# A change to a kernel

A Trainium2 kernel in raw Bass. Each change is traced through the code before it is run; then its result is given, and at the end why.

## The inputs

From the reference program:

~~~python
D_MODEL = 1024
BATCH = 1
SEQ = 256
DEPTH = 1
EPS = 1e-6
CHUNK = 128
SSD_INNER = D_MODEL
SSD_HEADDIM = 64
SSD_HEADS = SSD_INNER // SSD_HEADDIM
SSD_GROUPS = 2
SSD_STATE = 128
SSD_CONV = 4
SSD_CONV_DIM = SSD_INNER + 2 * SSD_GROUPS * SSD_STATE
LRU_WIDTH = D_MODEL
LRU_BLOCKS = 4
LRU_BLOCK = LRU_WIDTH // LRU_BLOCKS
LRU_CONV = 4
LRU_C = 8.0
RET_HEADS = 4
RET_QK_DIM = D_MODEL // (2 * RET_HEADS)
RET_V_DIM = D_MODEL // RET_HEADS
RET_WIDTH = RET_HEADS * RET_V_DIM
ROPE_BASE = 10000.0
FFN_DIM = 3 * D_MODEL
FFN_CONV = 3
N_BRANCHES = 3
IN_SPLITS = (SSD_INNER, SSD_CONV_DIM, SSD_HEADS, LRU_WIDTH, LRU_WIDTH,
             RET_HEADS * RET_QK_DIM, RET_HEADS * RET_QK_DIM, RET_WIDTH, RET_WIDTH,
             N_BRANCHES * D_MODEL)
IN_PROJ_DIM = sum(IN_SPLITS)
DEPTH_2 = 2
CTX_LEN = 256
GRID_W = 64
CONV_W = D_MODEL // 4
CONV_K = 31
MLSTM_DH = 64
MLSTM_W = D_MODEL // 4
MLSTM_HEADS = MLSTM_W // MLSTM_DH
MLSTM_CHUNK = 64
DIFF_DH = 64
Q_BLOCK = 128
def setup_inputs(seed=0):
    out = dict(first_inputs(seed))
    for name, value in second_inputs(seed + 1).items():
        if name != "x":
            out[name + "_2"] = value
    return out
def setup_inputs(seed=0):
    import zlib
    import numpy as np
    out = dict(_drawn_inputs(seed))
    spreads = {}
    factors = {'ssd_conv_b': 3.247,
     'ssd_norm': 4.365,
     'lru_b_a': 8.0,
     'lru_b_i': 8.0,
     'norm_ffn': 3.254,
     'ffn_conv_b': 4.229,
     'norm1_g_2': 5.349,
     'norm2_g_2': 4.538,
     'conv_b_2': 7.593,
     'conv_ln_g_2': 8.0,
     'conv_ln_b_2': 8.0,
     'mlstm_norm_g_2': 8.0,
     'diff_norm_g_2': 7.104,
     'final_g_2': 2.966}
    for name, (base, spread) in spreads.items():
        noise = np.random.default_rng([zlib.crc32(name.encode()), seed]).standard_normal(out[name].shape)
        drawn = base * np.exp(spread * noise) if base else spread * noise
        out[name] = jnp.asarray(drawn.astype(out[name].dtype))
    for name, factor in factors.items():
        out[name] = (out[name] * factor).astype(out[name].dtype)
    return out
~~~

## The kernel

This version passes the check below. Parts that the changes do not touch are left out, as marked.

~~~python
import math
from contextlib import ExitStack
import numpy as np
import concourse.bass as bass
from concourse import mybir
F32 = mybir.dt.float32
F32R = mybir.dt.float32r
U32 = mybir.dt.uint32
ALU = mybir.AluOpType
ACT = mybir.ActivationFunctionType
AX = mybir.AxisListType
P = 128
D = 1024
KT = D // P
# ... lines 15 to 22 left out
RET_H = 4
LRU_O = 8
ML_H, ML_D = 4, 64
DF_H = 4
CONV_K = 31
PEER_H, TOPK, NK = 8, 16, 128
LAYERS = 2
# ... lines 30 to 46 left out
SMALL, N_SMALL = small_columns()
# ... lines 48 to 60 left out
def shape_tables():
# ... lines 62 to 97 left out
    gamma = np.log(1.0 - np.exp2(-5.0 - np.arange(RET_H)))
# ... lines 99 to 126 left out
def build(nc, x, smalls, consts, mix_tables, tables, axial, w_in1, w_lru, w_br, w_o1, w_f1, w_f2, ada, w_in2,
          w_out2, w_q2, keys2, peer_u, peer_v, out):
    ctx = ExitStack()
    with ctx:
        def sb(name, shape):
            return ctx.enter_context(nc.sbuf_tensor(name, shape, F32))
# ... lines 133 to 138 left out
        H, H_r = pair_of("H", [P, KT, 2, T])
# ... lines 140 to 144 left out
        MODS = sb("MODS", [P, LAYERS, 48, 2])
        cond = H[:, 2, 0, :].rearrange("p (a b) -> p a b", b=32)
        arena_at = (nc.sbuf_base + 31) // 32 * 32
        arena = sb("arena", [P, n_arena])
        bank = [ctx.enter_context(nc.psum_tensor(f"bank{i}", [P, 512], F32)) for i in range(8)]
        w_ready = [ctx.enter_context(nc.semaphore(f"w_ready{i}")) for i in range(NS)]
        blocks_done = ctx.enter_context(nc.semaphore("blocks_done"))
# ... lines 152 to 154 left out
        def sm(name):
            o, n = SMALL[name]
            return SM[:, o:o + n]
        def mx(name):
            o, n = MIX[name]
            return MT[:, o:o + n]
        ident = cc("ident")
# ... lines 162 to 176 stand in the diff
                order += [(peer_u[l], i) for i in range(NK)]
                order += [(peer_v[l], i) for i in range(NK)]
        issued = [0]
        used = [0]
        def stream(sp, count):
            end = min(used[0] + count + NS, len(order))
            n = issued[0]
            while n < end:
                w, i = order[n]
                run = 1
                while n + run < end and order[n + run][0] is w and order[n + run][1] == i + run:
                    run += 1
                if n >= NS and run >= 4 * NS:
                    times = run // NS
                    with sp.Fori(0, times) as it:
                        for u in range(NS):
                            sp.wait_ge(blocks_done, it * NS + (n + u - NS + 1))
                            sp.dma_start(ring[:, (n + u) % NS, :], w[it * NS + (i + u)]).then_inc(w_ready[(n + u) % NS], 16)
                    n += times * NS
                else:
                    if n >= NS:
                        sp.wait_ge(blocks_done, n - NS + 1)
                    sp.dma_start(ring[:, n % NS, :], w[i]).then_inc(w_ready[n % NS], 16)
                    n += 1
            issued[0] = n
        def arrived(pe, n, it=None):
            value = 16 * (n // NS + 1)
            pe.wait_ge(w_ready[n % NS], value if it is None else it * 16 + value)
        def col(n, kt, width=P):
            return ring[:, n % NS, kt * width:(kt + 1) * width]
        def product(pe, n, out_ap, rhs, it=None):
# ... lines 208 to 210 left out
            mm.then_inc(blocks_done, 1)
        def high(act, n0, m, a_hi):
            arrived(act, n0 + m)
            if m >= NH:
                act.wait_ge(blocks_done, n0 + m - NH + 1)
            act.activation(ring_hi[:, m % NH, :], ring[:, (n0 + m) % NS, :], ACT.Copy).then_inc(a_hi, 1)
# ... lines 217 to 221 left out
        def product3(pe, n0, m, lows, o, x_hi, x_lo):
# ... lines 223 to 229 left out
            mm.then_inc(blocks_done, 1)
        def turn(pe, k, rows_, o, kept, turned):
            pe.wait_ge(kept, k + 1)
            for j in range(4):
                mm = pe.matmul(o[:, 8 * k + 2 * j:8 * k + 2 * j + 2], rows_[:, k % 2, j * P:(j + 1) * P], cc("gather"),
                               start=True, stop=True)
            mm.then_inc(turned, 1)
        def modulate(pe, n, k, acc, rows_, o, kept, turned):
            if k >= len(acc):
                pe.wait_ge(kept, k - len(acc) + 1)
            for g in range(4):
                arrived(pe, n + g)
                for e in range(2):
                    q = 2 * (g % 2) + e
# ... lines 244 to 250 stand in the diff
            if k >= 2:
                eng.wait_ge(turned, k - 1)
            dst, src = rows_[:, k % 2, :], acc[k % len(acc)][:, :]
            copy = eng.activation(dst, src, ACT.Copy) if eng is nc.scalar else eng.tensor_copy(dst, src)
            copy.then_inc(kept, 1)
        def keep_modulation(dve, l, o, first, count):
            dve.tensor_tensor(MODS[:, l, first:first + count, :], o[:, 0:2 * count].rearrange("p (a b) -> p a b", b=2),
                              sm(f"ada_b{l}")[:, first:first + count].unsqueeze(2).to_broadcast([P, count, 2]), ALU.add)
# ... lines 259 to 274 left out
        def rms_phase(jobs, parts=None):
            with Phase("squares", "sums", "inverse", "roots", "v_chain", "normed", "shifted", "highs") as (
                    block, squares, sums, inverse, roots, v_chain, normed, shifted, highs):
# ... lines 278 to 281 left out
                def _(sp):
                    stream(sp, 0)
                @block.scalar
                def _(act):
# ... lines 286 to 290 left out
                    for j in range(len(jobs)):
                        act.wait_ge(inverse, j + 1)
                        act.activation(rs[:, j % 2, :], rs[:, j % 2, :], ACT.Sqrt).then_inc(roots, 1)
                        if parts is not None:
                            for kt in range(KT):
                                act.wait_ge(normed if jobs[j][3] is None else shifted, KT * j + kt + 1)
                                act.activation(parts(j, kt)[0], jobs[j][1](kt), ACT.Copy).then_inc(highs, 1)
# ... lines 298 to 306 left out
                def _(dve):
                    link = linker(dve, v_chain)
# ... lines 309 to 342 left out
        def column(name, first=0):
# ... lines 344 to 375 left out
        n0 = used[0]
        with Phase("tables_in", "by_act", "by_dve", "a_chain", "v_chain", "dt_soft", "a_hi", "p_lo") as (
# ... lines 378 to 395 left out
            def _(dve):
                link = linker(dve, v_chain)
                link(dve.memset(one_row, 1.0))
                dve.wait_ge(blocks_done, n0 + 1)
                dve.tensor_scalar(dtT, bank[0][0:SSD_H, 0:T], sm("dt_bias")[0:SSD_H], None, ALU.add).then_inc(by_dve, 1)
                for b in range(1, 21):
                    _, dst, i = kinds[b]
                    w, bias, nb = (("ssd_conv_w", "ssd_conv_b", 12) if dst is xbc else ("lru_conv_w", "lru_conv_b", 8))
                    y, ps = dst[:, i, :], bank[b % 4]
                    dve.wait_ge(blocks_done, n0 + b + 1)
# ... lines 406 to 418 left out
            def _(act):
# ... lines 420 to 426 left out
                act.activation(acsT, acsT, ACT.Ln, bias=1.0).then_inc(dt_soft, 1)
                for b in range(85):
# ... lines 429 to 433 left out
                    if evac[b] == "act":
                        act.wait_ge(blocks_done, n0 + b + 1)
# ... lines 436 to 446 left out
        ada_rows = H[:, 0:2, :, :].rearrange("p k s t -> p k (s t)")
        n0 = used[0]
        with Phase("v_pad", "a_cond", "small_t", "xs_t", "cb_ps", "bc_ps", "y_ps", "yt_ps", "v_small", "v_xs", "v_cb", "v_seg",
# ... lines 450 to 456 left out
            def _(pe):
# ... lines 458 to 479 left out
                for h in range(SSD_H):
                    if h + 1 < SSD_H:
                        broadcast(h + 1)
                    if h == 0:
                        pe.wait_ge(v_cb, 2)
                        pe.wait_ge(a_cond, 1)
# ... lines 486 to 506 left out
            def _(act):
                act.wait_ge(v_pad, 1)
                act.activation(cond[:, :, 0:2], sm("cond").rearrange("p (a b) -> p a b", b=2), ACT.Silu).then_inc(a_cond, 1)
                for h in range(SSD_H):
                    if 2 <= h < 14:
                        keep_row(act, n0 + 4 * (h - 2), h - 2, [bank[5]], ada_rows, kept, turned)
# ... lines 513 to 515 left out
                for t in range(TT):
                    for c in range(2):
                        act.activation(y_tok[:, t, c * 512:(c + 1) * 512], bank[2 * t + c][:, :],
                                       ACT.Copy).then_inc(a_ytok, 1)
            @block.vector
            def _(dve):
                link = linker(dve, v_chain)
                dve.memset(cond, 0.0).then_inc(v_pad, 1)
# ... lines 524 to 528 left out
                for t in range(TT):
                    dve.wait_ge(xs_t, t + 1)
                    for c in range(2):
                        dve.tensor_tensor(
                            xs_tok[:, t, c * 512:(c + 1) * 512].rearrange("p (h e) -> p h e", e=SSD_P),
                            bank[2 * t + c][:, :].rearrange("p (h e) -> p h e", e=SSD_P),
                            dt_tok[:, t, c * 8:(c + 1) * 8].unsqueeze(2).to_broadcast([P, 8, SSD_P]),
# ... lines 536 to 554 left out
                for b in range(8):
                    dve.wait_ge(yt_ps, b + 1)
                    dve.scalar_tensor_tensor(xbc[:, b, :], xbc[:, b, :], sm("ssd_d")[:, b:b + 1],
                                             bank[4 + 3 * (b % 2)][:, 0:T], ALU.mult, ALU.add).then_inc(v_y, 1)
                dve.wait_ge(turned, 12)
                keep_modulation(dve, 0, bank[6], 0, 48)
                dve.wait_ge(v_y, 8)
                dve.tensor_tensor(xbc[:, 0:8, :], xbc[:, 0:8, :], z_gate, ALU.mult)
        used[0] += 48
        y_ssd = xbc
        A.at = mixer_mark
        rms_phase([(lambda kt: xbc[:, kt, :], lambda kt: xbc[:, kt, :], column("ssd_norm"), None)])
        A.at = mixer_mark
        r_g = A.take(8, T)
        i_g = A.take(8, T)
# ... lines 570 to 587 stand in the diff
                    if o >= 4:
                        pe.wait_ge(a_gates, 2 * (o - 3))
                    for w in range(2):
                        for k in range(2):
                            c = ((o % 4) * 2 + k) * P
                            mm = pe.matmul(bank[o % 4][:, w * T:(w + 1) * T], ring[:, (first + w) % NS, c:c + P],
                                           xl_conv[:, o // 2 * 2 + k, :], start=(k == 0), stop=(k == 1))
                        if o % 4 == 3:
# ... lines 596 to 605 stand in the diff
                lam = sm("lru_lambda")
                link(act.activation(sp_l[:, 0, :], lam, ACT.Abs))
                link(act.activation(sp_l[:, 0, :], sp_l[:, 0, :], ACT.Exp, scale=-1.0))
# ... lines 609 to 615 stand in the diff
                                   bias=sm("lru_b_a")[:, o:o + 1]).then_inc(a_gates, 1)
                    act.activation(i_g[:, o, :], bank[o % 4][:, T:2 * T], ACT.Sigmoid,
                                   bias=sm("lru_b_i")[:, o:o + 1]).then_inc(a_gates, 1)
# ... lines 619 to 625 left out
                for o in range(LRU_O):
                    act.wait_ge(v_u2, o + 1)
                    act.activation(u_t[:, o, :], u_t[:, o, :], ACT.Sqrt).then_inc(a_sqrt, 1)
            @block.vector
            def _(dve):
                link = linker(dve, v_chain)
                dve.wait_ge(a_sp, 1)
                link(dve.tensor_scalar(sp_l[:, 1, :], sm("lru_lambda"), -1.0, 0.0, ALU.mult, ALU.max))
# ... lines 634 to 663 stand in the diff
        tmp = A.take(2, T)
        sc = A.take(2, 384)
# ... lines 666 to 682 stand in the diff
                    if n >= 2:
                        pe.wait_ge(v_rot, n - 1)
                    pe.matmul(bank[n % 2][:, 0:T], mx("rot"), q, start=True, stop=True).then_inc(rot_ps, 1)
                for b in range(8):
                    if b >= 2:
                        pe.wait_ge(a_vt, b - 1)
                    for t in range(TT):
                        mm = pe.transpose(bank[2 + b % 2][:, t * P:(t + 1) * P], v_ret[:, b, t * P:(t + 1) * P], ident)
# ... lines 691 to 701 left out
                for h in range(RET_H):
                    if h + 1 < RET_H:
# ... lines 704 to 707 left out
                    for e in range(2):
                        v = slice((2 * h + e) * P, (2 * h + e + 1) * P)
                        o = bank[h % 2][:, e * T:(e + 1) * T]
# ... lines 711 to 719 stand in the diff
                        pe.wait_ge(v_inv, h - 1)
                    for e in range(2):
                        mm = pe.matmul(bank[4 + h % 2][:, 0:T], ones[:, :], ysq[:, h % 2, e, :], start=(e == 0),
                                       stop=(e == 1))
                    mm.then_inc(norm_ps, 1)
            @block.scalar
            def _(act):
                for b in range(8):
                    act.wait_ge(vt_ps, b + 1)
                    act.activation(v_tok[:, :, b * P:(b + 1) * P],
                                   bank[2 + b % 2][:, 0:T].rearrange("p (t c) -> p t c", t=TT), ACT.Copy).then_inc(a_vt, 1)
                for h in range(RET_H):
                    act.wait_ge(y_ps, h + 1)
                    act.activation(y_ret[:, 2 * h:2 * h + 2, :],
                                   bank[h % 2][:, :].rearrange("p (t c) -> p t c", t=2), ACT.Copy).then_inc(a_y, 1)
                    if h >= 2:
                        act.wait_ge(norm_ps, h - 1)
                    act.wait_ge(a_y, h + 1)
                    act.activation(ysq[:, h % 2, :, :], y_ret[:, 2 * h:2 * h + 2, :], ACT.Square).then_inc(a_sq, 1)
                for h in range(RET_H):
                    act.wait_ge(v_inv, h + 1)
                    act.activation(rs_r[:, h, :], rs_r[:, h, :], ACT.Sqrt).then_inc(a_root, 1)
            @block.vector
            def _(dve):
                link = linker(dve, v_chain)
                for n, (q, name) in enumerate(qk):
                    dve.wait_ge(rot_ps, n + 1)
                    dve.tensor_tensor(tmp[:, n % 2, :], bank[n % 2][:, 0:T], table(name + "_sin"), ALU.mult).then_inc(v_rot, 1)
# ... lines 748 to 765 stand in the diff
                    dve.reciprocal(rs_r[:, h, :], rs_r[:, h, :]).then_inc(v_inv, 1)
                for h in range(RET_H):
                    dve.wait_ge(a_root, h + 1)
# ... lines 769 to 777 stand in the diff
            tm = A.take(T)
            branches = [y_ret, y_lru, y_ssd]
            @block.sync
            def _(sp):
                stream(sp, 24)
# ... lines 783 to 788 left out
            def _(dve):
                link = linker(dve, v_chain)
                for b in range(24):
                    br, d = 2 - b // 8, b % 8
                    dve.wait_ge(blocks_done, n0 + b + 1)
# ... lines 794 to 800 left out
        used[0] += 24
        def residual(n, rhs, gain=None, streams=(1,), kgroups=1):
            n0 = used[0]
            both = len(streams) == 2
            width = 512 if both else T
            with Phase("by_dve") as (block, by_dve):
                @block.sync
                def _(sp):
                    stream(sp, n * kgroups)
                @block.tensor
                def _(pe):
                    for d in range(n):
                        if d >= 4:
                            pe.wait_ge(by_dve, (d - 3) * len(streams))
                        for g in range(kgroups):
# ... lines 816 to 820 left out
                            mm.then_inc(blocks_done, 1)
                @block.vector
                def _(dve):
                    for d in range(n):
                        dve.wait_ge(blocks_done, n0 + (d + 1) * kgroups)
                        for j, s in enumerate(streams):
                            ps = bank[d % 4][:, j * T:(j + 1) * T]
                            if gain is None:
# ... lines 829 to 832 left out
            used[0] += n * kgroups
# ... lines 834 to 837 left out
        n0 = used[0]
        with Phase("v_conv", "a_gelu", "by_dve", "v_chain", "a_hi", "p_lo") as (
                block, v_conv, a_gelu, by_dve, v_chain, a_hi, p_lo):
# ... lines 841 to 865 left out
            def _(dve):
                link = linker(dve, v_chain)
                def up(i):
                    dve.wait_ge(a_gelu, i + 1)
                    dve.wait_ge(blocks_done, n0 + 2 * i + 2)
                    dve.tensor_tensor(f[:, i, :], f[:, i, :], bank[(2 * i + 1) % 6][:, 0:T], ALU.mult).then_inc(by_dve, 1)
                for i in range(FFN_T):
                    y, ps = f[:, i, :], bank[2 * i % 6]
                    w = sm("ffn_conv_w")
                    dve.wait_ge(blocks_done, n0 + 2 * i + 1)
# ... lines 876 to 888 left out
        for l in range(LAYERS):
            last = l == LAYERS - 1
# ... lines 891 to 947 left out
            with Phase("by_act", "by_dve", "padded", "tables_in", "v_tap", "a_hi", "p_lo") as (
# ... lines 949 to 968 left out
                def _(act):
                    for m in range(NH):
                        high(act, n0, m, a_hi)
                    for b, (f, dst, i) in enumerate(kinds):
                        if evac[b] == "act":
                            act.wait_ge(blocks_done, n0 + b + 1)
                            act.activation(dst[:, i, first_of(b):], bank[b % 6][:, first_of(b):], f,
                                           scale=ML_D ** -0.5 if dst is mk else 1.0).then_inc(by_act, 1)
# ... lines 977 to 979 left out
                def _(dve):
                    gb = sm(f"gate_b{l}")
                    dve.wait_ge(blocks_done, n0 + 1)
# ... lines 983 to 985 left out
                    for i in range(2):
                        dve.wait_ge(by_act, i + 1)
                        dve.wait_ge(blocks_done, n0 + 4 + i)
# ... lines 989 to 993 left out
                    for k in range(CONV_K):
                        for i in range(2):
# ... lines 996 to 998 left out
                            if k == 0:
                                dve.tensor_scalar(y, src, tap, sm(f"conv_b{l}")[:, i:i + 1], ALU.mult, ALU.add).then_inc(v_tap, 1)
# ... lines 1001 to 1007 left out
            with Phase("mean_ps", "v_cent", "a_csq", "var_ps", "v_inv", "a_root", "v_norm", "v_chain") as (
# ... lines 1009 to 1013 left out
                def _(dve):
# ... lines 1015 to 1021 left out
                    dve.reciprocal(crs[:, t0:], crs[:, t0:]).then_inc(v_inv, 1)
                    dve.wait_ge(a_root, 1)
# ... lines 1024 to 1036 left out
                def _(act):
# ... lines 1038 to 1040 left out
                    act.wait_ge(v_inv, 1)
                    act.activation(crs[:, t0:], crs[:, t0:], ACT.Sqrt).then_inc(a_root, 1)
# ... lines 1043 to 1071 left out
            with Phase("zeroed", "a_soft", "v_lf", "v_state", "a_en", "tok_ps", "v_tok", "vt_ps", "v_vt", "bc_ps",
# ... lines 1073 to 1086 left out
                def _(act):
# ... lines 1088 to 1090 left out
                    act.activation(Lt, Lt, ACT.Ln, bias=1.0).then_inc(a_soft, 1)
# ... lines 1092 to 1103 left out
                    act.activation(ms, ms, ACT.Sqrt).then_inc(a_root, 1)
# ... lines 1105 to 1148 left out
                def _(dve):
# ... lines 1150 to 1173 left out
                    for h in range(ML_H):
# ... lines 1175 to 1198 left out
                        for d in range(2):
# ... lines 1200 to 1207 left out
                            rb = rec[:, d, a:4].unsqueeze(2).to_broadcast([P, nt, ML_D])
# ... lines 1209 to 1226 left out
                    dve.wait_ge(a_root, 1)
                    dve.tensor_tensor(hv, hv, mv_.unsqueeze(2).to_broadcast([P, 4 * nt, ML_D]), ALU.mult).then_inc(v_hn, 1)
                    for b in range(2):
                        dve.wait_ge(ht_ps, b + 1)
                        dve.scalar_tensor_tensor(mix[:, 2 + b, t0:], bank[b][:, t0:], sm(f"ml_norm{l}"), mo[:, b, t0:],
                                                 ALU.mult, ALU.mult)
            A.at = conv_mark
            dv_tok = A.take(4, 4 * P)
            tmp = A.take(2, T)
            E = A.take(2, 2, 2 * T)
            pT = A.take(2, 2 * T)
            stats = A.take(2, 8)
            yd = A.take(DF_H, 2 * T)
            drs = A.take(2, 2 * T)
# ... lines 1241 to 1256 stand in the diff
                        if n >= 2:
                            pe.wait_ge(v_rot, n - 1)
                        pe.matmul(bank[n % 2][:, 0:T], mx("rot"), q, start=True, stop=True).then_inc(rot_ps, 1)
                    for b in range(4):
                        if b >= 2:
                            pe.wait_ge(a_vt, b - 1)
                        for tt in range(4):
                            mm = pe.transpose(bank[2 + b % 2][:, tt * P:(tt + 1) * P], dv[:, b, tt * P:(tt + 1) * P], ident)
                        mm.then_inc(vt_ps, 1)
                    pe.wait_ge(v_p_rot, 8)
                    pe.wait_ge(a_vt, 4)
                    def scores(n):
                        h, qt = items[n]
                        if n >= 2:
                            pe.wait_ge(a_exp, 2 * (n - 1))
                        nk = keys_of(qt)
                        for s in range(2):
                            r = slice(64 * s, 64 * s + 64)
                            mm = pe.matmul(bank[2 * (n % 2) + s][:, 0:nk], dq[r, h, qt * P:(qt + 1) * P], dk[r, h, 0:nk],
                                           start=True, stop=True)
                        mm.then_inc(sc_ps, 1)
                    scores(0)
                    for n, (h, qt) in enumerate(items):
                        if n + 1 < len(items):
# ... lines 1281 to 1290 stand in the diff
                            pe.wait_ge(v_o, n - 1)
# ... lines 1292 to 1298 stand in the diff
                            pe.wait_ge(v_inv, h - 1)
                        pe.matmul(bank[h % 2][:, t0:], ones[:, :], E[:, h % 2, 1, t0:], start=True,
                                  stop=True).then_inc(norm_ps, 1)
                @block.scalar
                def _(act):
                    for b in range(4):
                        act.wait_ge(vt_ps, b + 1)
                        act.activation(dv_tok[:, :, b * P:(b + 1) * P],
                                       bank[2 + b % 2][:, :].rearrange("p (t c) -> p t c", t=4), ACT.Copy).then_inc(a_vt, 1)
                    def softmax(n):
                        nk = keys_of(items[n][1])
                        act.wait_ge(v_max, n + 1)
                        for s in range(2):
# ... lines 1312 to 1324 stand in the diff
                            act.wait_ge(norm_ps, h - 1)
                        act.activation(E[:, h % 2, 1, t0:], yd[:, h, t0:], ACT.Square).then_inc(a_sq, 1)
                    for h in range(DF_H):
                        act.wait_ge(v_inv, h + 1)
                        act.activation(drs[:, h % 2, t0:], drs[:, h % 2, t0:], ACT.Sqrt).then_inc(a_root, 1)
# ... lines 1330 to 1335 stand in the diff
                        dve.tensor_tensor(tmp[:, n % 2, :], bank[n % 2][:, 0:T], ax_t[:, 1, :], ALU.mult).then_inc(v_rot, 1)
                        link(dve.tensor_tensor(q, q, ax_t[:, 0, :], ALU.mult))
                        dve.wait_ge(v_rot, n + 1)
                        dve.tensor_tensor(q, q, tmp[:, n % 2, :], ALU.add).then_inc(v_p_rot, 1)
                    dve.tensor_scalar(dg, sm(f"df_norm{l}"), 1.0 - lam_init, None, ALU.mult)
                    def maxima(n):
                        nk = keys_of(items[n][1])
                        st = stats[:, n % 2, :]
                        dve.wait_ge(sc_ps, n + 1)
                        for s in range(2):
                            w = dve.tensor_reduce(st[:, 4 + s:5 + s], bank[2 * (n % 2) + s][:, 0:nk], AX.X, ALU.max)
                        link(w)
                        dve.tensor_scalar(st[:, 0:2], st[:, 4:6], -0.125, None, ALU.mult).then_inc(v_max, 1)
                    def keep(n):
                        h, qt = items[n]
                        dve.wait_ge(o_ps, n + 1)
                        dve.tensor_copy(yd[:, h, qt * P:(qt + 1) * P], bank[6 + n % 2][:, 0:P]).then_inc(v_o, 1)
                    maxima(0)
                    for n, (h, qt) in enumerate(items):
                        nk = keys_of(qt)
                        st = stats[:, n % 2, :]
                        dve.wait_ge(a_exp, 2 * (n + 1))
                        link(dve.reciprocal(st[:, 6:8], st[:, 2:4]))
                        dve.tensor_tensor(st[:, 7:8], st[:, 7:8], nlam, ALU.mult).then_inc(v_chain2, 1)
                        link(dve.tensor_scalar(E[:, n % 2, 0, 0:nk], E[:, n % 2, 0, 0:nk], st[:, 6:7], None, ALU.mult))
                        dve.wait_ge(v_chain2, n + 1)
                        dve.scalar_tensor_tensor(E[:, n % 2, 0, 0:nk], E[:, n % 2, 1, 0:nk], st[:, 7:8],
                                                 E[:, n % 2, 0, 0:nk], ALU.mult, ALU.add).then_inc(v_p, 1)
                        if n + 1 < len(items):
                            maxima(n + 1)
# ... lines 1366 to 1371 stand in the diff
                        dve.reciprocal(drs[:, h % 2, t0:], drs[:, h % 2, t0:]).then_inc(v_inv, 1)
# ... lines 1373 to 1378 stand in the diff
            rms_phase(norm_jobs(gain2, 24, streams))
            R = [A.take(3, T) for _ in streams]
            peer_mark = A.at
# ... lines 1382 to 1386 left out
            n0 = used[0]
            with Phase("by_act", "keys_in") as (block, by_act, keys_in):
                @block.sync
                def _(sp):
                    sp.dma_start(KK.rearrange("p a b -> p (a b)"), keys2[l]).then_inc(keys_in, 16)
                    stream(sp, 8)
                    sp.wait_ge(keys_in, 16)
                @block.tensor
                def _(pe):
                    for b in range(8):
                        if b >= 4:
                            pe.wait_ge(by_act, b - 3)
                        product(pe, n0 + b, bank[b % 4][:, t0:],
                                lambda kt: H[:, kt, t0 // T:, :].rearrange("p s t -> p (s t)"))
                @block.scalar
                def _(act):
                    for b in range(8):
                        act.wait_ge(blocks_done, n0 + b + 1)
                        act.activation(qT[:, b, t0:], bank[b % 4][:, t0:], ACT.Copy).then_inc(by_act, 1)
            used[0] += 8
# ... lines 1407 to 1422 left out
            for j, s in enumerate(streams):
                routing = route if j == 0 else []
                n0 = used[0]
                x_hi_, x_lo_ = H_r[:, :, 1 - s, :], H_r[:, :, s, :]
                with Phase("spilled", "x_hi", "x_lo", "s_ps", "a_s", "v_read", "v_diff", "a_e", "v_found", "t_ps", "a_t",
                           "v_chain", "a_hi", "p_lo", "a_gelu") as (
                        block, spilled, x_hi, x_lo, s_ps, a_s, v_read, v_diff, a_e, v_found, t_ps, a_t, v_chain, a_hi, p_lo,
# ... lines 1430 to 1432 left out
                    def _(sp):
                        if routing and not last:
                            sp.dma_start(spill, H[:, :, 1, :]).then_inc(spilled, 16)
                        stream(sp, NK)
                        if routing and not last:
                            sp.wait_ge(spilled, 16)
                    @block.gpsimd
                    def _(pool):
# ... lines 1441 to 1444 left out
                        def low(m, it=None):
                            pool.wait_ge(a_hi, m + 1 if it is None else it * 12 + (m + 1))
# ... lines 1447 to 1455 left out
                    def _(pe):
# ... lines 1457 to 1470 left out
                        def up(c, it=None, first=False):
                            pe.wait_ge(p_lo, c + 1 if it is None else it * 12 + (c + 1))
                            if not first:
                                pe.wait_ge(a_gelu, c - 3 if it is None else it * 12 + (c - 3))
# ... lines 1475 to 1480 left out
                            mm.then_inc(blocks_done, 1)
# ... lines 1482 to 1503 left out
                    def _(act):
                        if routing and not last:
                            act.wait_ge(spilled, 16)
                        for kt in range(KT):
                            act.activation(x_hi_[:, kt, :], H[:, kt, s, :], ACT.Copy).then_inc(x_hi, 1)
                        def high(m, it=None):
                            arrived(act, n0 + m, None if it is None else it * 3)
                            if m >= NH:
                                act.wait_ge(blocks_done, (n0 + m - NH + 1) if it is None else it * 12 + (n0 + m - NH + 1))
                            act.activation(ring_hi[:, m % NH, :], ring[:, (n0 + m) % NS, :], ACT.Copy).then_inc(a_hi, 1)
                        def gelu(c, it=None):
                            act.wait_ge(blocks_done, (n0 + c + 1) if it is None else it * 12 + (n0 + c + 1))
                            row = S[:, c, :] if it is None else S[:, bass.ds(it * 12 + c, 1), :].rearrange("p a t -> p (a t)")
                            act.activation(row, bank[4 + c % 4][:, 0:T], ACT.Gelu).then_inc(a_gelu, 1)
                        for n, tt in enumerate(routing):
                            for b in range(4):
                                act.wait_ge(s_ps, 2 * n + b % 2 + 1)
                                act.activation(SC[n][:, 8 * (b % 2) + b // 2:8 * (b % 2) + 8:2, :],
                                               bank[b][:, :].rearrange("p (h n) -> p h n", h=4), ACT.Copy).then_inc(a_s, 1)
# ... lines 1523 to 1531 left out
                        def keep_found(n):
# ... lines 1533 to 1535 left out
                            act.activation(dst[:, :, (tt % 2) * P:(tt % 2 + 1) * P],
                                           bank[0][:, 0:384].rearrange("p (a b) -> p a b", a=3), ACT.Copy).then_inc(a_t, 1)
# ... lines 1538 to 1625 left out
                with Phase("v_neg", "v_hot", "a_gap", "a_hot", "p_hot", "g_ps", "v_g") as (
                        block, v_neg, v_hot, a_gap, a_hot, p_hot, g_ps, v_g):
                    groups = T // 4
# ... lines 1629 to 1641 left out
                    def _(act):
                        act.wait_ge(v_neg, 2)
                        def hot_rows(g, q, it=0):
                            if g >= 4:
                                act.wait_ge(g_ps, it * 4 + (g - 3))
                            for u in (2, 3):
                                act.activation(gap[:, 2 * q + u - 2, :], cc("iota"), ACT.Abs,
                                               bias=neg[:, 0, bass.ds(it * 16 + (4 * g + u), 1)]).then_inc(a_gap, 1)
                            act.wait_ge(a_gap, it * 8 + (2 * g + 2))
                            for u in (2, 3):
                                t = it * 16 + (4 * g + u)
                                act.activation(hotA[:, 4 * q + u, :], gap[:, 2 * q + u - 2, :], ACT.Relu,
                                               bias=wts[:, bass.ds(t, 1)], scale=neg[:, 1, bass.ds(t, 1)]).then_inc(a_hot, 1)
# ... lines 1655 to 1705 left out
                with Phase("back", "a_hi", "v_lo", "v_whi", "v_w") as (block, back, a_hi, v_lo, v_whi, v_w):
                    @block.sync
                    def _(sp):
                        if s == 0:
                            sp.dma_start(H[:, :, 1, :], spill).then_inc(back, 16)
# ... lines 1711 to 1714 left out
                    def _(act):
                        def high(m, it=None):
                            arrived(act, n0 + m, None if it is None else it * 3)
                            if m >= NH or it is not None:
                                act.wait_ge(blocks_done, (n0 + m - NH + 1) if it is None else it * 12 + (n0 + m - NH + 1))
                            act.activation(ring_hi[:, m % NH, :], ring[:, (n0 + m) % NS, :], ACT.Copy).then_inc(a_hi, 1)
# ... lines 1721 to 1728 left out
                    def _(dve):
                        def low(m, it=None):
                            dve.wait_ge(a_hi, m + 1 if it is None else it * 12 + (m + 1))
# ... lines 1732 to 1734 left out
                        def split(c, it=None, first=False):
                            if not first:
                                dve.wait_ge(blocks_done, (n0 + c - 1) if it is None else it * 12 + (n0 + c - 1))
                            w = S[:, c, :] if it is None else S[:, bass.ds(it * 12 + c, 1), :].rearrange("p a t -> p (a t)")
                            dve.tensor_copy(W_hi[:, c % 2, :], w).then_inc(v_whi, 1)
                            dve.wait_ge(v_whi, c + 1 if it is None else it * 12 + (c + 1))
# ... lines 1741 to 1753 left out
                    def _(pe):
                        def down(c, it=None, start=False, stop=False):
                            pe.wait_ge(v_lo, c + 1 if it is None else it * 12 + (c + 1))
                            pe.wait_ge(v_w, c + 1 if it is None else it * 12 + (c + 1))
# ... lines 1758 to 1767 left out
                            mm.then_inc(blocks_done, 1)
# ... lines 1769 to 1777 left out
                with Phase("a_y", "t_ps", "v_x") as (block, a_y, t_ps, v_x):
# ... lines 1779 to 1782 left out
                    def _(act):
                        for c in range(2):
                            for t in range(TT):
                                act.activation(y_tok[:, t, c * 512:(c + 1) * 512], bank[2 * t + c][:, :],
                                               ACT.Copy).then_inc(a_y, 1)
# ... lines 1788 to 1804 left out
        with Phase("stored") as (block, stored):
            @block.sync
            def _(sp):
                sp.dma_start(out, H[:, :, 1, :]).then_inc(stored, 16)
# ... lines 1809 to 1819 left out
def lay_out(i):
    z = np.zeros
    sm = z((P, N_SMALL), np.float32)
# ... lines 1823 to 1859 left out
    for l in range(LAYERS):
# ... lines 1861 to 1880 left out
        order = [w[:, 256:512], w[:, 0:256], w[:, 1280:1536], w[:, 512:1280], w[:, 1552:3088]]
# ... lines 1882 to 1905 left out
~~~

## The check

Each version is built for the chip and then run in the instruction-level simulator with its race detector on. The run must end, and the outputs must be finite and agree with the reference within bounds. A version can fail by a data race, a semaphore race, a deadlock, NaN or inf, wrong values, a read of memory that it has not written, or a refusal by the build. The simulator fills memory that was never written with NaN and refuses most reads of bytes that still belong to an earlier tile.

## Change 1, to the kernel above

~~~diff
--- before.py
+++ after.py
@@ -162,15 +162,15 @@
         order = []
         order += [(w_in1, i) for i in range(85)]
         order += [(ada[0], i) for i in range(48)]
-        order += [(w_lru, i) for i in (0, 1)] + [(ada[1], i) for i in range(12)]
-        order += [(w_lru, i) for i in (2, 3)] + [(ada[1], i) for i in range(12, 24)]
-        order += [(ada[1], i) for i in range(24, 48)]
+        order += [(w_lru, i) for i in range(4)]
         order += [(w_br, i) for i in range(24)]
         order += [(w_o1, i) for i in range(8)]
         order += [(w_f1, i) for i in range(48)]
         order += [(w_f2, i) for i in range(24)]
         for l in range(LAYERS):
             order += [(w_in2[l], i) for i in range(25)]
+            if l == 0:
+                order += [(ada[1], i) for i in range(48)]
             order += [(w_out2[l], i) for i in range(8)]
             order += [(w_q2[l], i) for i in range(8)]
             for _ in range(2 if l == 0 else 1):
@@ -244,7 +244,7 @@
                     mm = pe.matmul(acc[k % len(acc)][32 * q:32 * q + 32, :], cond[:, 2 * g + e, :],
                                    ring[:, (n + g) % NS, e * 512:(e + 1) * 512], start=(g < 2), stop=(g >= 2))
                 mm.then_inc(blocks_done, 1)
-            if k:
+            if k and o is not None:
                 turn(pe, k - 1, rows_, o, kept, turned)
         def keep_row(eng, n, k, acc, rows_, kept, turned):
             eng.wait_ge(blocks_done, n + 4)
@@ -570,18 +570,17 @@
         sp_l = A.take(3, 8)
         n0 = used[0]
         with Phase("v_c", "a_lam", "v_r", "a_r", "a_sp", "v_sp", "gates_ps", "a_gates", "a_exp", "v_u2",
-                   "a_sqrt", "v_u", "v_scan", "a_chain", "v_chain", "kept", "turned") as (
+                   "a_sqrt", "v_u", "v_scan", "a_chain", "v_chain") as (
                 block, v_c, a_lam, v_r, a_r, a_sp, v_sp, gates_ps, a_gates, a_exp, v_u2, a_sqrt, v_u, v_scan,
-                a_chain, v_chain, kept, turned):
+                a_chain, v_chain):
             u_t = A.take(8, T)
-            ada_rows = H[:, 0:2, :, :].rearrange("p k s t -> p k (s t)")
             @block.sync
             def _(sp):
-                stream(sp, 28)
+                stream(sp, 4)
             @block.tensor
             def _(pe):
                 for o in range(LRU_O):
-                    first = n0 + o // 4 * 14
+                    first = n0 + o // 4 * 2
                     if o % 4 == 0:
                         arrived(pe, first)
                         arrived(pe, first + 1)
@@ -596,10 +595,6 @@
                             mm.then_inc(blocks_done, 1)
                     if o % 4 != 3:
                         mm.then_inc(gates_ps, 1)
-                    else:
-                        for k in range(3):
-                            modulate(pe, first + 2 + 4 * k, o // 4 * 3 + k, [bank[5], bank[7]], ada_rows, bank[6], kept, turned)
-                turn(pe, 5, ada_rows, bank[6], kept, turned)
             @block.scalar
             def _(act):
                 link = linker(act, a_chain)
@@ -609,7 +604,7 @@
                 act.activation(sp_l[:, 0, :], sp_l[:, 0, :], ACT.Ln, bias=1.0).then_inc(a_sp, 1)
                 for o in range(LRU_O):
                     if o % 4 == 3:
-                        act.wait_ge(blocks_done, n0 + o // 4 * 14 + 2)
+                        act.wait_ge(blocks_done, n0 + o // 4 * 2 + 2)
                     else:
                         act.wait_ge(gates_ps, o + 1 - o // 4)
                     act.activation(r_g[:, o, :], bank[o % 4][:, 0:T], ACT.Sigmoid,
@@ -634,30 +629,21 @@
                 link(dve.tensor_tensor(sp_l[:, 0, :], sp_l[:, 1, :], sp_l[:, 0, :], ALU.add))
                 dve.tensor_scalar(sp_l[:, 1, :], sp_l[:, 0, :], 8.0, None, ALU.mult)
                 dve.tensor_scalar(sp_l[:, 2, :], sp_l[:, 0, :], -8.0, None, ALU.mult).then_inc(v_sp, 1)
-                def keep(k):
-                    keep_row(dve, n0 + k // 3 * 14 + 2 + k % 3 * 4, k, [bank[5], bank[7]], ada_rows, kept, turned)
-                for k in range(3):
-                    keep(k)
                 dve.wait_ge(a_gates, 16)
                 link(dve.tensor_tensor(i_g, i_g, xl_conv, ALU.mult))
-                keep(3)
                 for o in range(LRU_O):
                     dve.wait_ge(a_exp, o + 1)
                     a, u, xo = r_g[:, o, :], u_t[:, o, :], xl_conv[:, o, :]
                     link(dve.tensor_tensor(xo, a, a, ALU.mult))
                     link(dve.scalar_tensor_tensor(u, xo, 1.0, u, ALU.add, ALU.mult))
                     dve.tensor_scalar(u, u, 1e-34, None, ALU.max).then_inc(v_u2, 1)
-                keep(4)
                 for o in range(LRU_O):
                     dve.wait_ge(a_sqrt, o + 1)
                     a, u = r_g[:, o, :], u_t[:, o, :]
                     link(dve.tensor_tensor(u, u, i_g[:, o, :], ALU.mult))
                     link(dve.tensor_tensor_scan(u, a, u, 0.0, ALU.mult, ALU.add))
                     dve.tensor_tensor(xl_conv[:, o, :], u, y_gate[:, o, :], ALU.mult)
-                keep(5)
-                dve.wait_ge(turned, 6)
-                keep_modulation(dve, 1, bank[6], 0, 24)
-        used[0] += 28
+        used[0] += 4
         y_lru = xl_conv
         A.at = mixer_mark
         v_tok = A.take(TT, D)
@@ -666,17 +652,15 @@
         y_ret = A.take(8, T)
         ysq = A.take(2, 2, T)
         rs_r = A.take(RET_H, T)
-        ada_rows = H[:, 0:2, :, :].rearrange("p k s t -> p k (s t)")
         n0 = used[0]
         with Phase("rot_ps", "v_rot", "rotated", "vt_ps", "a_vt", "sc_ps", "v_sc", "y_ps", "a_y", "a_sq", "norm_ps",
-                   "v_inv", "a_root", "v_chain", "kept", "turned") as (
+                   "v_inv", "a_root", "v_chain") as (
                 block, rot_ps, v_rot, rotated, vt_ps, a_vt, sc_ps, v_sc, y_ps, a_y, a_sq, norm_ps, v_inv, a_root,
-                v_chain, kept, turned):
-            taken = [2, 2, 1, 1]
+                v_chain):
             qk = [(q_ret[:, h, :], "ret") for h in range(RET_H)] + [(k_ret[:, h, :], "retk") for h in range(RET_H)]
             @block.sync
             def _(sp):
-                stream(sp, 24)
+                stream(sp, 0)
             @block.tensor
             def _(pe):
                 for n, (q, _) in enumerate(qk):
@@ -711,9 +695,6 @@
                         pe.matmul(o, v_tok[:, 0, v], sc[:, h % 2, 0:T], start=True, stop=False)
                         mm = pe.matmul(o[:, P:T], v_tok[:, 1, v], sc[:, h % 2, T:384], start=False, stop=True)
                     mm.then_inc(y_ps, 1)
-                    for k in range(sum(taken[:h]), sum(taken[:h + 1])):
-                        modulate(pe, n0 + 4 * k, k, [bank[2], bank[3]], ada_rows, bank[7], kept, turned)
-                turn(pe, 5, ada_rows, bank[7], kept, turned)
                 for h in range(RET_H):
                     pe.wait_ge(a_sq, h + 1)
                     if h >= 2:
@@ -748,18 +729,12 @@
                     link(dve.tensor_tensor(q, q, table(name + "_cos"), ALU.mult))
                     dve.wait_ge(v_rot, n + 1)
                     dve.tensor_tensor(q, q, tmp[:, n % 2, :], ALU.add).then_inc(rotated, 1)
-                def keep(h):
-                    for k in range(sum(taken[:h]), sum(taken[:h + 1])):
-                        keep_row(dve, n0 + 4 * k, k, [bank[2], bank[3]], ada_rows, kept, turned)
                 for h in range(RET_H):
                     dve.wait_ge(sc_ps, h + 1)
                     if h >= 2:
                         dve.wait_ge(y_ps, h - 1)
                     dve.tensor_tensor(sc[:, h % 2, :], bank[4 + h % 2][:, 0:384],
                                       table("ret_mask")[:, h * 384:(h + 1) * 384], ALU.mult).then_inc(v_sc, 1)
-                    if h:
-                        keep(h - 1)
-                keep(RET_H - 1)
                 for h in range(RET_H):
                     dve.wait_ge(norm_ps, h + 1)
                     link(dve.tensor_scalar(rs_r[:, h, :], bank[4 + h % 2][:, 0:T], 1.0 / T, EPS, ALU.mult, ALU.add))
@@ -769,9 +744,6 @@
                     y = y_ret[:, 2 * h:2 * h + 2, :]
                     link(dve.tensor_tensor(y, y, rs_r[:, h, :].unsqueeze(1).to_broadcast([P, 2, T]), ALU.mult))
                     dve.tensor_tensor(y, y, g_gate[:, 2 * h:2 * h + 2, :], ALU.mult)
-                dve.wait_ge(turned, 6)
-                keep_modulation(dve, 1, bank[7], 24, 24)
-        used[0] += 24
         merged = z_gate
         n0 = used[0]
         with Phase("by_dve", "v_chain") as (block, by_dve, v_chain):
@@ -1241,16 +1213,20 @@
             dg = A.take(1)
             items = [(h, qt) for h in range(DF_H) for qt in (range(2, 4) if last else range(4))]
             with Phase("rot_ps", "v_rot", "rotated", "vt_ps", "a_vt", "sc_ps", "v_max", "a_exp", "v_p", "pt_ps",
-                       "a_pt", "o_ps", "v_o", "a_sq", "norm_ps", "v_inv", "a_root", "v_chain", "v_p_rot", "v_chain2") as (
+                       "a_pt", "o_ps", "v_o", "a_sq", "norm_ps", "v_inv", "a_root", "v_chain", "v_p_rot", "v_chain2", "v_pad", "a_cond", "kept", "turned") as (
                     block, rot_ps, v_rot, rotated, vt_ps, a_vt, sc_ps, v_max, a_exp, v_p, pt_ps, a_pt, o_ps, v_o,
-                    a_sq, norm_ps, v_inv, a_root, v_chain, v_p_rot, v_chain2):
+                    a_sq, norm_ps, v_inv, a_root, v_chain, v_p_rot, v_chain2, v_pad, a_cond, kept, turned):
                 ax_t = A.take(2, T)
+                ada_rows = H[:, 0:2, :, :].rearrange("p k s t -> p k (s t)")
+                groups = [] if last else list(range(12))
+                n0 = used[0]
+                modulation = [bank[6 + i][:, 256:352].rearrange("p (k u s) -> p k u s", u=4, s=2) for i in range(2)]
                 qk = [dq[:, h, T:] for h in range(DF_H)] + [dk[:, h, T:] for h in range(DF_H)]
                 keys_of = lambda qt: T if qt < 2 else 2 * T
                 @block.sync
                 def _(sp):
                     sp.dma_start(ax_t.rearrange("p a b -> p (a b)"), axial).then_inc(rotated, 16)
-                    stream(sp, 0)
+                    stream(sp, 4 * len(groups))
                 @block.tensor
                 def _(pe):
                     for n, q in enumerate(qk):
@@ -1281,10 +1257,10 @@
                             scores(n + 1)
                         nk = keys_of(qt)
                         pe.wait_ge(v_p, n + 1)
-                        if n >= 2:
-                            pe.wait_ge(a_pt, n - 1)
+                        if n:
+                            pe.wait_ge(a_pt, n)
                         for k in range(nk // P):
-                            mm = pe.transpose(bank[4 + n % 2][:, k * P:(k + 1) * P], E[:, n % 2, 0, k * P:(k + 1) * P], ident)
+                            mm = pe.transpose(bank[4][:, k * P:(k + 1) * P], E[:, n % 2, 0, k * P:(k + 1) * P], ident)
                         mm.then_inc(pt_ps, 1)
                         pe.wait_ge(a_pt, n + 1)
                         if n >= 2:
@@ -1292,7 +1268,13 @@
                         for k in range(nk // P):
                             mm = pe.matmul(bank[6 + n % 2][:, 0:P], dv_tok[:, k, h * P:(h + 1) * P],
                                            pT[:, n % 2, k * P:(k + 1) * P], start=(k == 0), stop=(k == nk // P - 1))
+                        if n - 1 in groups:
+                            turn(pe, n - 1, ada_rows, bank[6 + n % 2][:, 256:512], kept, turned)
                         mm.then_inc(o_ps, 1)
+                        if n in groups:
+                            if n == 0:
+                                pe.wait_ge(a_cond, 1)
+                            modulate(pe, n0 + 4 * n, n, [bank[5]], ada_rows, None, kept, turned)
                     for h in range(DF_H):
                         pe.wait_ge(a_sq, h + 1)
                         if h >= 2:
@@ -1312,13 +1294,19 @@
                             act.activation(E[:, n % 2, s, 0:nk], bank[2 * (n % 2) + s][:, 0:nk], ACT.Exp,
                                            bias=stats[:, n % 2, s:s + 1], scale=0.125,
                                            accum_out=stats[:, n % 2, 2 + s:3 + s]).then_inc(a_exp, 1)
+                    if groups:
+                        act.wait_ge(v_pad, 1)
+                        act.activation(cond[:, :, 0:2], sm("cond").rearrange("p (a b) -> p a b", b=2),
+                                       ACT.Silu).then_inc(a_cond, 1)
                     softmax(0)
                     for n, (h, qt) in enumerate(items):
                         if n + 1 < len(items):
                             softmax(n + 1)
+                        if n - 1 in groups:
+                            keep_row(act, n0 + 4 * (n - 1), n - 1, [bank[5]], ada_rows, kept, turned)
                         nk = keys_of(qt)
                         act.wait_ge(pt_ps, n + 1)
-                        act.activation(pT[:, n % 2, 0:nk], bank[4 + n % 2][:, 0:nk], ACT.Copy).then_inc(a_pt, 1)
+                        act.activation(pT[:, n % 2, 0:nk], bank[4][:, 0:nk], ACT.Copy).then_inc(a_pt, 1)
                     act.wait_ge(v_o, len(items))
                     for h in range(DF_H):
                         if h >= 2:
@@ -1330,6 +1318,8 @@
                 @block.vector
                 def _(dve):
                     link = linker(dve, v_chain)
+                    if groups:
+                        dve.memset(cond, 0.0).then_inc(v_pad, 1)
                     dve.wait_ge(rotated, 16)
                     for n, q in enumerate(qk):
                         dve.wait_ge(rot_ps, n + 1)
@@ -1366,6 +1356,13 @@
                         if n:
                             keep(n - 1)
                     keep(len(items) - 1)
+                    if groups:
+                        dve.wait_ge(turned, 12)
+                        for i in range(2):
+                            into = MODS[:, 1, :, :].rearrange("p (k u) s -> p k u s", u=4)[:, i:12:2]
+                            bias = sm("ada_b1").rearrange("p (k u) -> p k u", u=4)[:, i:12:2]
+                            dve.tensor_tensor(into, modulation[1 - i][:, i:12:2],
+                                              bias.unsqueeze(3).to_broadcast([P, 6, 4, 2]), ALU.add)
                     for h in range(DF_H):
                         dve.wait_ge(norm_ps, h + 1)
                         link(dve.tensor_scalar(drs[:, h % 2, t0:], bank[h % 2][:, t0:], 1.0 / P, EPS, ALU.mult, ALU.add))
@@ -1373,6 +1370,7 @@
                         dve.wait_ge(a_root, h + 1)
                         dve.scalar_tensor_tensor(mix[:, 4 + h, t0:], yd[:, h, t0:], dg, drs[:, h % 2, t0:],
                                                  ALU.mult, ALU.mult)
+            used[0] += 4 * len(groups)
             A.at = mix_mark
             residual(8, lambda kt: mix[:, kt, t0:], gain=lambda d, s: mod[:, 16 + d, s:s + 1], streams=streams)
             A.at = layer_mark
~~~

### Trace

1. The hunks in order.
- `order`: the four `w_lru` blocks become contiguous. The 48 `ada[1]` blocks move behind `w_in2[0]`.
- `modulate`: `turn` is skipped when `o is None`.
- LRU phase: 28 blocks become 4, `first` steps by 2. The keeps, turns, `kept`/`turned` and banks 5, 6, 7 leave.
- Retention phase: 24 blocks become 0. Modulation in banks 2, 3, 7 leaves.
- Layer attention phase: four semaphores are added, plus `ada_rows` and `cond` in `H`, bank 5 as accumulator, and columns 256:352 of banks 6 and 7 for turned rows. Transposes use bank 4 only. `used[0]` grows by 48 in layer 0.

2. Does the stream stay aligned with its consumers? `it * 3` in `arrived` against `it * 12` blocks gives NS = 4. SSD modulation uses 48 blocks and prefetches the 4 `w_lru` blocks; LRU consumes 4 with `first = n0` and `n0 + 2`. Retention consumes none, and merging consumes 24 `w_br`. In layer 0, `w_in2` has 25 blocks and prefetches 4 of `ada[1]`. `stream(sp, 48)` then has 44 `ada` blocks and 4 `w_out2` blocks left. The run of 44 is at least 16, so `Fori` makes 11 trips starting at i = 4. Its first wait is `blocks_done >= n - 3`, which is the release of the slot. The total stays 48, so later indices equal the old ones. Layer 1 has `groups = []` and adds 0, matching `if l == 0`.

3. LRU counts. At o = 3, `blocks_done` rises twice, once per w, so ACT's `n0 + 0 + 2` is exact. At o = 7 it waits `n0 + 4`. `gates_ps` at o = 4 is 4 (o = 0, 1, 2, 4), and `o + 1 - o // 4` = 4. PE's bank reuse still rests on `a_gates >= 2 * (o - 3)`. The removed keeps held waits on `blocks_done` and `turned` only. DVE's overwrite of `xl_conv` still follows `wait_ge(a_gates, 16)`, which follows every PE read of it. The remaining DVE dependent pairs carry `link` or go through ACT.

4. Retention. The removed waits are PE's on `kept` and `w_ready`, DVE's on `blocks_done` and `turned`, and SP's on `blocks_done`. Could a norm matmul into bank 4 overtake the DVE read of scores there? The lines carrying PE's `v_sc` wait are left out, but they are outside the hunks, and the removed `kept` waits only trailed each head's y matmuls. For h >= 2, the norm matmul waits `v_inv >= h - 1`. Nothing printed depends on the removed waits.

5. Are `cond` and `ada_rows` free in the layer attention? `cond` is `H[:, 2, 0, :]`, 8 × 32 values; `ada_rows` is H planes 0 and 1, [128, 2, 512]. They are disjoint. Printed attention operands (`dq`, `dk`, `dv_tok`, `E`, `pT`, `yd`) are not H, and the output projection reads `mix`. `rms_phase(norm_jobs(gain2, ...))` follows before the query projection reads H. The body of `norm_jobs` is left out. DVE memsets all of `cond`; ACT waits `v_pad` before Silu on columns 0:2; PE waits `a_cond >= 1` before group 0. All bytes read are written.

6. Accumulator bank 5. Layer 0 has 16 items and groups 0 to 11. Trip 0: PE runs `modulate(0)` after item 0. Trip 1: ACT runs `softmax(2)`, then `keep_row(0)` waiting `n0 + 4`, then the copy from bank 4. PE waits `a_pt >= 2`, attends, turns 0 with `kept >= 1`, then `modulate(1)` also waits `kept >= 1`. Trip 6: `keep_row(5)` waits `turned >= 4`, meaning turns 0 to 3, and turn 3 came in trip 4; row slot 1 is free. Trip 12: `keep_row(11)` and turn 11, with no modulate. Thus bank 5 is written only after its last ACT read. The four quadrants each start once at g = 0 or 1 and accumulate at g = 2 or 3. By the Trainium skill's PSUM page, clearing is per bank and quadrant, so these groups do not clear one another.

7. Can the smaller transpose buffer collide or deadlock? Transposes for item n write bank 4 after `a_pt >= n`, the end of ACT's copy n - 1. ACT's keep before copy n needs modulate n - 1, issued by PE in the preceding trip. DVE's `keep(n - 1)` needs `o_ps >= n`, incremented by attention n - 1, likewise in the preceding trip. `softmax(n + 1)` needs `maxima(n + 1)`, whose score matmul PE issues at the head of trip n. Every requirement points backward, so no cycle forms.

8. The sharp place is `turn(...)` before `mm.then_inc(o_ps, 1)`. `turn` has its own local `mm`; the outer name still denotes the last attention matmul. So `o_ps` can rise while four turn matmuls are still writing the same bank. Can DVE's `tensor_copy` from `bank[6 + n % 2]` collide with them? The columns are disjoint, but the PSUM page says a collision is by bank and quadrant, so that does not help.

9. Following DVE for n = 1: `keep(1)` is called in trip 2, after `maxima(3)`. That function waits `sc_ps >= 4`, raised by `scores(3)`, which PE issues at the head of trip 2, after turn 0 and modulate 1 of trip 1. The TensorE page states that matmuls complete in program order, so turn 0 has finished. A middle case, n = 6: `keep(6)` follows `maxima(8)`, `sc_ps >= 9`, after turn 5. The last turn is at n = 12: `keep(12)` follows `maxima(14)`, `sc_ps >= 15`, issued in trip 13. Items 14 and 15, the only keeps without a `maxima` before them in their trip, have no turn. In reverse, turn at n writes the bank after `v_o >= n - 1`, covering `keep(n - 2)`. The early increment is covered both ways.

10. Do later attention groups damage turned columns? Turn k uses offset 256 + 8k, ending at 352 for k = 11; attention uses 0:128. A start flag clears bits, not data, and no turn falls within an open attention group. Even k lands at n odd, bank 7, `modulation[1]`; i = 0 reads `modulation[1 - 0]` at k = 0, 2, ..., 10. Odd k is read from bank 6. Only written columns are read.

11. The final DVE read follows `keep(15)` and `turned >= 12`, so attention in banks 6 and 7 is over; norm matmuls write banks 0 and 1. Operands are [128, 6, 4, 2] fp32, one from PSUM and a broadcast bias from SBUF. Destination index 4k + u matches `8 * k + 2 * j`. This is legal for VectorE.

12. Is `MODS[:, 1]` read before this phase? Printed layer 0 use is `mod[:, 16 + d, ...]`; the definition of `mod` and lines 834 to 837 and 891 to 947 are left out. No printed line reads layer 1's half early. The new tuple of names lists the four additions in the same order as the strings.

13. The riskiest access is the turn sharing a bank with DVE's pending attention copy. `maxima(n + 1)` with its `sc_ps` wait, ahead of `keep(n - 1)`, closes it. Stream positions, bank parity and rows also agree. The remaining doubt is an unseen use of H or of layer 1's `MODS`. The forecast is that the version passes.

Verdict before the run: it passes the check (chance of passing: 85 in 100).

### Result

The version passed the check. It also gave the right result on a Trainium2 chip.

## Why change 1 passed

A near version failed with a data race:

~~~text
PsumBankConflict: PSUM bank conflict (core 0): PE WRITE(bank6) and the earlier DVE READ(bank6) both use PSUM bank 6, partitions 0-31, and nothing orders them: the earlier instruction is DVE instruction #798 and engine PE is only synchronized with DVE instructions through #797.
Prior Instruction I-10048 : DVE TensorCopy wait:S[o_ps]>=1 out=[dt.float32@arena_set+29488:[[36100, 128], [1, 128]]] in=[dt.float32@bank6_set:[[512, 128], [1, 128]]]  update:S[v_o]++1
[cut]
~~~

From that version to this one (the hunks that bear on the fault; one other is left out):

~~~diff
--- before.py
+++ after.py
@@ -245,5 +245,5 @@
                                    ring[:, (n + g) % NS, e * 512:(e + 1) * 512], start=(g < 2), stop=(g >= 2))
                 mm.then_inc(blocks_done, 1)
-            if k:
+            if k and o is not None:
                 turn(pe, k - 1, rows_, o, kept, turned)
         def keep_row(eng, n, k, acc, rows_, kept, turned):
@@ -1221,6 +1221,5 @@
                 groups = [] if last else list(range(12))
                 n0 = used[0]
-                o_of = [bank[6][:, i * P:(i + 1) * P] for i in range(2)]
-                turned_to = bank[6][:, 256:512]
+                modulation = [bank[6 + i][:, 256:352].rearrange("p (k u s) -> p k u s", u=4, s=2) for i in range(2)]
                 qk = [dq[:, h, T:] for h in range(DF_H)] + [dk[:, h, T:] for h in range(DF_H)]
                 keys_of = lambda qt: T if qt < 2 else 2 * T
@@ -1259,8 +1258,8 @@
                         nk = keys_of(qt)
                         pe.wait_ge(v_p, n + 1)
-                        if n >= 2:
-                            pe.wait_ge(a_pt, n - 1)
+                        if n:
+                            pe.wait_ge(a_pt, n)
                         for k in range(nk // P):
-                            mm = pe.transpose(bank[4 + n % 2][:, k * P:(k + 1) * P], E[:, n % 2, 0, k * P:(k + 1) * P], ident)
+                            mm = pe.transpose(bank[4][:, k * P:(k + 1) * P], E[:, n % 2, 0, k * P:(k + 1) * P], ident)
                         mm.then_inc(pt_ps, 1)
                         pe.wait_ge(a_pt, n + 1)
@@ -1268,13 +1267,13 @@
                             pe.wait_ge(v_o, n - 1)
                         for k in range(nk // P):
-                            mm = pe.matmul(o_of[n % 2], dv_tok[:, k, h * P:(h + 1) * P],
+                            mm = pe.matmul(bank[6 + n % 2][:, 0:P], dv_tok[:, k, h * P:(h + 1) * P],
                                            pT[:, n % 2, k * P:(k + 1) * P], start=(k == 0), stop=(k == nk // P - 1))
+                        if n - 1 in groups:
+                            turn(pe, n - 1, ada_rows, bank[6 + n % 2][:, 256:512], kept, turned)
                         mm.then_inc(o_ps, 1)
                         if n in groups:
                             if n == 0:
                                 pe.wait_ge(a_cond, 1)
-                            modulate(pe, n0 + 4 * n, n, [bank[7]], ada_rows, turned_to, kept, turned)
-                        elif n - 1 in groups:
-                            turn(pe, n - 1, ada_rows, turned_to, kept, turned)
+                            modulate(pe, n0 + 4 * n, n, [bank[5]], ada_rows, None, kept, turned)
                     for h in range(DF_H):
                         pe.wait_ge(a_sq, h + 1)
@@ -1305,8 +1304,8 @@
                             softmax(n + 1)
                         if n - 1 in groups:
-                            keep_row(act, n0 + 4 * (n - 1), n - 1, [bank[7]], ada_rows, kept, turned)
+                            keep_row(act, n0 + 4 * (n - 1), n - 1, [bank[5]], ada_rows, kept, turned)
                         nk = keys_of(qt)
                         act.wait_ge(pt_ps, n + 1)
-                        act.activation(pT[:, n % 2, 0:nk], bank[4 + n % 2][:, 0:nk], ACT.Copy).then_inc(a_pt, 1)
+                        act.activation(pT[:, n % 2, 0:nk], bank[4][:, 0:nk], ACT.Copy).then_inc(a_pt, 1)
                     act.wait_ge(v_o, len(items))
                     for h in range(DF_H):
@@ -1341,5 +1340,5 @@
                         h, qt = items[n]
                         dve.wait_ge(o_ps, n + 1)
-                        dve.tensor_copy(yd[:, h, qt * P:(qt + 1) * P], o_of[n % 2]).then_inc(v_o, 1)
+                        dve.tensor_copy(yd[:, h, qt * P:(qt + 1) * P], bank[6 + n % 2][:, 0:P]).then_inc(v_o, 1)
                     maxima(0)
                     for n, (h, qt) in enumerate(items):
~~~

The delicate place is the bank holding both an attention result and the turned rows. In the near version `o_of` put both item parities in `bank[6]`, as was `turned_to`, while PE still waited only `pe.wait_ge(v_o, n - 1)`, and that from n = 2. At n = 1 nothing held PE back from bank 6 while `keep(0)` read it. The message names exactly that reader, DVE TensorCopy with `wait:S[o_ps]>=1`, ordered only through #797. It does not name the PE instruction; likely it is item 1's first matmul, which comes before turn 0.

Here the output is `bank[6 + n % 2][:, 0:P]`. Item 1 and turn 0 use bank 7; item 2 returns to bank 6 after `v_o >= 1`. In general item n and turn n - 1 follow `keep(n - 2)`, the previous reader of that bank. The opposite order, `keep(n)` against a turn issued after the matmul carrying `o_ps`, is held by `maxima(n + 2)`: its `sc_ps >= n + 3` comes from scores issued after the turn. Moving the accumulator to bank 5, with transposes confined to bank 4 under `a_pt >= n`, frees bank 7.

The rule, from the message and the PSUM page, counts bank and quadrant; disjoint columns do not help.

The trace in hindsight. Steps 8 and 9 decided it: they took the shared bank, found that `o_ps` can rise before the turn ends, and closed both directions with `sc_ps` and `v_o >= n - 1`. The same wait with alternating banks is what the near version lacked. Step 5 (that attention operands lie outside H), step 12 (early use of layer 1's `MODS`) and step 4's `v_sc` wait rested on left-out lines. The pass settles them for the simulator's check; the separate chip run gave the right result.

To carry over. When extra TensorE output is placed in a double-buffered PSUM bank, check by bank and quadrant that each wait covers the bank's previous reader, and that a later engine read also waits for writes issued after the matmul that signals it.
